# Hybrid block kernel: the output projection's operands stored already split, row loads issued apart from their norms, PSUM sums shared between products, and the last product run row by row

A Trainium2 kernel in Tile, reviewed for correctness before it was run.

## The reference

~~~python
import jax, jax.numpy as jnp
from jax import lax
import numpy as np
D_MODEL = 1024
BATCH = 1
SEQ = 2048
DEPTH = 1
CONV_WIDTH = 3
CONV_DIM = D_MODEL
CONV_GROUPS = 8
SGU_DIM = D_MODEL
SGU_HEADS = 8
SGU_HEAD_DIM = SGU_DIM // SGU_HEADS
CHUNK = 128
N_BRANCHES = 2
D_FF = 4 * D_MODEL
IN_COLS = 3 * CONV_DIM + 2 * SGU_DIM + N_BRANCHES * D_MODEL
EPS = 1e-6
kernel_name = "hybrid_shortconv_chunked_sgu_block"
SPLIT_POINTS = [
    CONV_DIM,
    2 * CONV_DIM,
    3 * CONV_DIM,
    3 * CONV_DIM + SGU_DIM,
    3 * CONV_DIM + 2 * SGU_DIM,
    3 * CONV_DIM + 2 * SGU_DIM + D_MODEL,
]
def rms_norm(x, g):
    xf = x.astype(jnp.float32)
    y = xf * lax.rsqrt(jnp.mean(xf * xf, axis=-1, keepdims=True) + EPS)
    return (y * g.astype(jnp.float32)).astype(x.dtype)
def layer_norm(x, g, b):
    xf = x.astype(jnp.float32)
    mu = jnp.mean(xf, axis=-1, keepdims=True)
    xc = xf - mu
    var = jnp.mean(xc * xc, axis=-1, keepdims=True)
    y = xc * lax.rsqrt(var + EPS) * g.astype(jnp.float32) + b.astype(jnp.float32)
    return y.astype(x.dtype)
def causal_depthwise_conv(z, w):
    seq = z.shape[1]
    zp = jnp.pad(z, ((0, 0), (CONV_WIDTH - 1, 0), (0, 0)))
    y = w[0] * zp[:, 0:seq]
    for k in range(1, CONV_WIDTH):
        y = y + w[k] * zp[:, k:k + seq]
    return y
def chunked_spatial_gating(u, v, w_s, b_s, ln_g, ln_b):
    bsz, seq, _ = v.shape
    n_chunks = seq // CHUNK
    vn = layer_norm(v, ln_g, ln_b).reshape(bsz, n_chunks, CHUNK, SGU_HEADS, SGU_HEAD_DIM)
    causal_mask = jnp.tril(jnp.ones((CHUNK, CHUNK), dtype=w_s.dtype))
    mixed = jnp.einsum('hts,bnshd->bnthd', w_s * causal_mask, vn)
    mixed = mixed + jnp.transpose(b_s)[None, None, :, :, None]
    return u * mixed.reshape(bsz, seq, SGU_DIM)
def setup_inputs(seed: int = 0) -> dict:
    key = jax.random.key(seed)
    ks = jax.random.split(key, 14)
    f32 = jnp.float32
    x = jax.random.normal(ks[0], (BATCH, SEQ, D_MODEL), f32)
    norm_mix = 1.0 + 0.02 * jax.random.normal(ks[1], (DEPTH, D_MODEL), f32)
    w_in = jax.random.normal(ks[2], (DEPTH, D_MODEL, IN_COLS), f32) * D_MODEL ** -0.5
    conv_w = jax.random.normal(ks[3], (DEPTH, CONV_WIDTH, CONV_DIM), f32) * CONV_WIDTH ** -0.5
    sgu_w = jax.random.normal(ks[4], (DEPTH, SGU_HEADS, CHUNK, CHUNK), f32) * CHUNK ** -0.5
    sgu_b = 1.0 + 0.02 * jax.random.normal(ks[5], (DEPTH, SGU_HEADS, CHUNK), f32)
    sgu_ln_g = 1.0 + 0.02 * jax.random.normal(ks[6], (DEPTH, SGU_DIM), f32)
    sgu_ln_b = 0.02 * jax.random.normal(ks[7], (DEPTH, SGU_DIM), f32)
    w_out = jax.random.normal(ks[8], (DEPTH, D_MODEL, D_MODEL), f32) * D_MODEL ** -0.5
    norm_mlp = 1.0 + 0.02 * jax.random.normal(ks[9], (DEPTH, D_MODEL), f32)
    w_ff1 = jax.random.normal(ks[10], (DEPTH, D_MODEL, D_FF), f32) * D_MODEL ** -0.5
    w_ff2 = jax.random.normal(ks[11], (DEPTH, D_FF, D_MODEL), f32) * D_FF ** -0.5
    final_norm = 1.0 + 0.02 * jax.random.normal(ks[12], (D_MODEL,), f32)
    return {
        "x": x, "norm_mix": norm_mix, "w_in": w_in, "conv_w": conv_w,
        "sgu_w": sgu_w, "sgu_b": sgu_b, "sgu_ln_g": sgu_ln_g, "sgu_ln_b": sgu_ln_b,
        "w_out": w_out, "norm_mlp": norm_mlp, "w_ff1": w_ff1, "w_ff2": w_ff2,
        "final_norm": final_norm,
    }
def reference(x, norm_mix, w_in, conv_w, sgu_w, sgu_b, sgu_ln_g, sgu_ln_b,
              w_out, norm_mlp, w_ff1, w_ff2, final_norm):
    for l in range(DEPTH):
        h = rms_norm(x, norm_mix[l])
        proj = jnp.einsum('bsd,dc->bsc', h, w_in[l])
        c_gate, b_gate, a_in, u, v, g_a, g_b = jnp.split(proj, SPLIT_POINTS, axis=-1)
        y_a = b_gate * causal_depthwise_conv(c_gate * a_in, conv_w[l])
        y_b = chunked_spatial_gating(jax.nn.gelu(u), jax.nn.gelu(v), sgu_w[l], sgu_b[l],
                                     sgu_ln_g[l], sgu_ln_b[l])
        merged = jax.nn.sigmoid(g_a) * y_a + jax.nn.sigmoid(g_b) * y_b
        x = x + jnp.einsum('bsd,de->bse', merged, w_out[l])
        h = rms_norm(x, norm_mlp[l])
        hid = jnp.square(jax.nn.relu(jnp.einsum('bsd,df->bsf', h, w_ff1[l])))
        x = x + jnp.einsum('bsf,fd->bsd', hid, w_ff2[l])
    return rms_norm(x, final_norm)
_first_inputs = setup_inputs
def setup_inputs(seed=0):
    import zlib
    import numpy as np
    out = dict(_first_inputs(seed))
    spreads = {}
    factors = {'norm_mix': 2.697,
     'sgu_b': 35.988,
     'sgu_ln_g': 52.123,
     'sgu_ln_b': 54.375,
     'norm_mlp': 12.8,
     'final_norm': 8.237}
    for name, (base, spread) in spreads.items():
        noise = np.random.default_rng([zlib.crc32(name.encode()), seed]).standard_normal(out[name].shape)
        drawn = base * np.exp(spread * noise) if base else spread * noise
        out[name] = __import__('jax').numpy.asarray(drawn.astype(out[name].dtype))
    for name, factor in factors.items():
        out[name] = (out[name] * factor).astype(out[name].dtype)
    return out
_narrow_inputs = setup_inputs
def setup_inputs(seed=0):
    out = dict(_narrow_inputs(seed))
    wider = {'sgu_b': 3.86, 'sgu_ln_g': 4.08, 'sgu_ln_b': 4.08, 'final_norm': 3.21}
    for name, times in wider.items():
        mean = out[name].mean()
        out[name] = (mean + times * (out[name] - mean)).astype(out[name].dtype)
    return out
_drawn_inputs = setup_inputs
def setup_inputs(seed=0):
    import zlib
    import numpy as np
    out = dict(_drawn_inputs(seed))
    spreads = {}
    factors = {}
    for name, (base, spread) in spreads.items():
        noise = np.random.default_rng([zlib.crc32(name.encode()), seed]).standard_normal(out[name].shape)
        drawn = base * np.exp(spread * noise) if base else spread * noise
        out[name] = __import__('jax').numpy.asarray(drawn.astype(out[name].dtype))
    for name, factor in factors.items():
        out[name] = (out[name] * factor).astype(out[name].dtype)
    return out
~~~

## The kernel before

This version passed the check below.

~~~python
from contextlib import ExitStack
import concourse.bass as bass
import concourse.tile as tile
from concourse import mybir
from concourse.masks import make_identity
from concourse._compat import with_exitstack
F32 = mybir.dt.float32
F32R = mybir.dt.float32r
BF16 = mybir.dt.bfloat16
AF = mybir.ActivationFunctionType
ALU = mybir.AluOpType
P = 128
D = 1024
KT = D // P
EPS = 1e-6
HB = 512
BLK = 2 * HB
CH = HB // P
WARM = 20
NF = 32
NPAIR = NF // 2
ORDER = "1674253"
GROUP = {"1": "b", "6": "b", "7": "b", "4": "b", "2": "d", "5": "c", "3": "c"}
ROW_ORDER = "1265734"
QUARTER = {"2": (0, 0), "3": (0, 1), "4": (1, 0), "5": (1, 1)}
ROW_QUARTERS = {
    "1": ((0, 0),), "2": ((0, 0),), "6": ((0, 1),), "5": ((1, 1), (0, 1)),
    "7": ((1, 1),), "3": ((0, 1),), "4": ((1, 0),),
}
C_SEG, B_SEG, A_SEG, U_SEG, V_SEG, GA_SEG, GB_SEG = range(7)
G_MIX, G_MLP, G_CONV, G_LN = 0, 1, 2, 5
@with_exitstack
def hybrid_block_kernel(
    ctx: ExitStack,
    tc: tile.TileContext,
    x: bass.AP,
    norm_mix: bass.AP,
    w_in: bass.AP,
    conv_w: bass.AP,
    sgu_w: bass.AP,
    sgu_b: bass.AP,
    sgu_ln_g: bass.AP,
    sgu_ln_b: bass.AP,
    w_out: bass.AP,
    norm_mlp: bass.AP,
    w_ff1: bass.AP,
    w_ff2: bass.AP,
    final_norm: bass.AP,
    out: bass.AP,
):
    nc = tc.nc
    x, out = x[0], out[0]
    w_in, w_out, w_ff1, w_ff2 = w_in[0], w_out[0], w_ff1[0], w_ff2[0]
    S = x.shape[0]
    NBLK = S // BLK
    H = sgu_w.shape[1]
    lo, hi = slice(0, HB), slice(HB, D)
    def pool(name, bufs, **kw):
        return ctx.enter_context(tc.tile_pool(name=name, bufs=bufs, reuse_waits="tile", **kw))
    const = pool("const", 1)
    stat = pool("stat", 12)
    psum = ctx.enter_context(tc.tile_pool(name="psum", bufs=8, space=bass.MemoryType.PSUM))
    hold = pool("hold", 1)
    wunit = pool("wunit", 4)
    rawq = pool("rawq", 9)
    half = pool("half", 8)
    big = pool("big", 12)
    count = [0]
    def nm(s):
        count[0] += 1
        return f"{s}_{count[0]}"
    def slot(dt=F32):
        return big.tile([P, D], dt, tag="big", name=nm("big"))
    def hf(dt=F32):
        return half.tile([P, HB], dt, tag="hf", name=nm("hf"))
    def rq():
        return rawq.tile([P, HB], F32, tag="rq", name=nm("rq"))
    def wtile():
        return wunit.tile([P, 2, HB], F32R, tag="wu", name=nm("wu"))
    def bank():
        return psum.tile([P, HB], F32, tag="ps", name=nm("ps"))
    def small(n):
        return stat.tile([P, n], F32, tag=f"st{n}", name=nm("st"))
    def held(place, dt=F32R):
        shape = [P, 2, CH, HB] if dt == F32R else [P, CH, D]
        return hold.tile(shape, dt, tag=f"hold{place}", name=nm("hold"))
    def add(o, a, b):
        nc.vector.tensor_tensor(o, a, b, ALU.add)
    def sub(o, a, b):
        nc.vector.tensor_tensor(o, a, b, ALU.subtract)
    def mul(o, a, b):
        nc.vector.tensor_tensor(o, a, b, ALU.mult)
    def copy(o, a):
        nc.scalar.activation(o, a, AF.Copy)
    def split(h, l, src):
        copy(h, src)
        sub(l, src, h.bitcast(F32))
    def split_new(src):
        u = wtile()
        split(u[:, 0, :], u[:, 1, :], src)
        return u
    def passes(ps, stat_of, mov_of, first, last, goes_on=False):
        for n, (a, b) in enumerate(((0, 0), (0, 1), (1, 0))):
            nc.tensor.matmul(
                ps,
                lhsT=stat_of(a),
                rhs=mov_of(b),
                start=first and n == 0,
                stop=last and n == 2,
                skip_group_check=goes_on,
            )
    ident = const.tile([P, P], F32, name="ident")
    make_identity(nc, ident)
    mhalf = const.tile([P, 1], F32, name="mhalf")
    nc.gpsimd.memset(mhalf, -0.5)
    junk = const.tile([P, D], BF16, name="junk")
    vecs = const.tile([P, 6 * KT], F32, name="vecs")
    zt = const.tile([P, 2, 2 + BLK], F32, name="zt")
    tails = const.tile([P, KT, 2], F32, name="tails")
    def dram(name, shape):
        return tc.dram_tile(shape, F32, name=name)
    blocks = range(NBLK)
    x1d = [[dram(f"x1d{b}_{i}", [P, D]) for i in range(2 * CH)] for b in blocks]
    h1d = [{p: dram(f"h1d{b}_{p}", [P, CH, HB]) for p in ORDER + "x"} for b in blocks]
    h2d = [{p: dram(f"h2d{b}_{p}", [P, CH, HB]) for p in ORDER} for b in blocks]
    mixd = [[dram(f"mixd{b}_{h}", [P, BLK]) for h in range(H)] for b in blocks]
    md = [{p: dram(f"md{b}_{p}", [P, CH, HB]) for p in ORDER} for b in blocks]
    hidd = [{p: dram(f"hidd{b}_{p}", [P, NPAIR, HB]) for p in ORDER} for b in blocks]
    sgd = [dram(f"sgd{i}", [P, D]) for i in range(3)]
    def vec(row, k):
        return vecs[:, row * KT + k : row * KT + k + 1]
    def load_vecs():
        rows = const.tile([6 * KT, P], F32, name="vec_rows")
        for n, v in ((G_MIX, norm_mix[0]), (G_MLP, norm_mlp[0]), (G_LN, sgu_ln_g[0])):
            nc.sync.dma_start(
                out=rows[n * KT : (n + 1) * KT, :], in_=v.rearrange("(k p) -> k p", p=P)
            )
        nc.sync.dma_start(
            out=rows[G_CONV * KT : (G_CONV + 3) * KT, :],
            in_=conv_w[0].rearrange("w (k p) -> (w k) p", p=P),
        )
        ps = bank()
        nc.tensor.transpose(ps[:, : 6 * KT], rows, ident[: 6 * KT, : 6 * KT])
        nc.vector.tensor_copy(vecs, ps[:, : 6 * KT])
    def rstd_of(ssq):
        v = small(1)
        nc.vector.tensor_scalar(v, ssq, 1.0 / D, EPS, ALU.mult, ALU.add)
        r = small(1)
        nc.gpsimd.tensor_tensor(r, v, mhalf, ALU.pow)
        return r
    def rms_row(t):
        ssq = small(1)
        nc.scalar.activation(junk, t, AF.Square, accum_out=ssq)
        nc.vector.tensor_scalar(t, t, rstd_of(ssq), None, ALU.mult)
    def quarter_jobs(row_of, g_row, dst, first_too=False):
        st = {}
        def begin(i):
            t = slot()
            nc.sync.dma_start(out=t, in_=row_of(i))
            rms_row(t)
            st[i] = t
        def turned(i):
            t, a = st.pop(i), slot()
            for k0 in (0, CH):
                ps = bank()
                for k in range(CH):
                    nc.tensor.transpose(
                        ps[:, k * P : (k + 1) * P], t[:, (k0 + k) * P : (k0 + k + 1) * P], ident
                    )
                g = vecs[:, g_row * KT + k0 : g_row * KT + k0 + CH]
                nc.vector.tensor_tensor(
                    a[:, k0 * P : (k0 + CH) * P].rearrange("p (k t) -> p k t", k=CH),
                    ps.rearrange("p (k t) -> p k t", k=CH),
                    g.unsqueeze(2).to_broadcast([P, CH, P]),
                    ALU.mult,
                )
            st["a", i] = a
        def sums(r):
            a1, a2 = st.pop(("a", r)), st.pop(("a", r + CH))
            a11, a12, a21, a22 = a1[:, lo], a1[:, hi], a2[:, lo], a2[:, hi]
            def sink(p, a):
                nc.gpsimd.dma_start(out=dst[p][:, r, :], in_=a)
            sink("1", a11)
            s1, s2, s3, s4 = hf(), hf(), hf(), hf()
            add(s1, a21, a22)
            sub(s2, s1, a11)
            sink("6", s2)
            sub(s3, a11, a21)
            sink("7", s3)
            sink("4", a22)
            sink("2", a12)
            sink("5", s1)
            sub(s4, a12, s2)
            sink("3", s4)
            if first_too:
                sink("x", a21)
        return begin, turned, sums
    def quarters(hq, src, p, place=None):
        parts = []
        def load():
            for q in range(2):
                t = slot()
                r = src[p][:, 2 * q : 2 * q + 2, :]
                nc.sync.dma_start(out=t.rearrange("p (r c) -> p r c", r=2), in_=r)
                parts.append(t)
        def prep():
            t = held(place or p)
            for q, part in enumerate(parts):
                a, b = [
                    t[:, e, :, 2 * q * P : 2 * (q + 1) * P].rearrange("p k (r t) -> p r k t", r=2)
                    for e in range(2)
                ]
                split(a, b, part.rearrange("p (r k t) -> p r k t", r=2, k=CH))
            hq[p] = t
        return load, prep
    def step(load, prep, run):
        return {"load": load, "prep": prep, "run": run, "before": []}
    def nothing():
        pass
    def bring(s, load, prep):
        f, g = s["load"], s["prep"]
        s["load"] = lambda: (load(), f())
        s["prep"] = lambda: (prep(), g())
    def drive(steps, loads_ahead, prep_ahead):
        nl, npre = 0, 0
        for s, st in enumerate(steps):
            while nl < min(len(steps), s + loads_ahead + 1):
                steps[nl]["load"]()
                nl += 1
            while npre < min(len(steps), s + prep_ahead + 1):
                steps[npre]["prep"]()
                npre += 1
            for f in st["before"]:
                f()
            st["run"]()
    def weight_sums(p, raw, st, keep):
        b11, b12, b21, b22 = raw
        if p == "6":
            sub(b11, b12, b11)
            sub(b12, b22, b12)
        if p == "6" or (p == "4" and not keep):
            t = hf()
            sub(t, b22, b11)
            st["t2"] = t
        if p == "4":
            sub(st["t2"], b21, st["t2"])
        return {
            "1": b11, "6": st.get("t2"), "7": b12, "4": st.get("t2"),
            "2": b21, "5": b11, "3": b22,
        }[p]
    def pair_steps(hq, cols, sink):
        raw, units, st = [], {}, {}
        def load():
            for n in range(2):
                for k in range(2):
                    t = rq()
                    src = cols[n][k * HB : (k + 1) * HB, :]
                    nc.sync.dma_start(
                        out=t.rearrange("p (k c) -> p k c", k=CH),
                        in_=src.rearrange("(k p) c -> p k c", p=P),
                    )
                    raw.append(t)
        def prep(p):
            b11, b21, b12, b22 = raw
            units[p] = split_new(weight_sums(p, (b11, b12, b21, b22), st, True))
        def run(p):
            first = p in "125"
            if first:
                st[GROUP[p]] = bank()
            ps = st[GROUP[p]]
            u, h = units.pop(p), hq[p]
            for k in range(CH):
                passes(
                    ps,
                    lambda a: u[:, a, k * P : (k + 1) * P],
                    lambda b: h[:, b, k, :],
                    first and k == 0,
                    k == CH - 1,
                    not first,
                )
            if p in "167":
                st["s" + p] = hf()
                copy(st["s" + p], ps)
            else:
                m, n = QUARTER[p]
                sink(m, n, ps, {"2": st["s1"], "3": st["s6"], "5": st["s7"], "4": None}[p])
        return {
            p: step(load if p == "1" else nothing, lambda p=p: prep(p), lambda p=p: run(p))
            for p in ORDER
        }
    def stagger(pairs):
        place = {}
        for i, pr in enumerate(pairs):
            for n, p in enumerate(ORDER):
                place[7 * i + 2 * n + 1] = pr[p]
        return [place[k] for k in sorted(place)]
    def plus(t, ps, addend):
        if addend is None:
            return ps
        add(t, ps, addend)
        return t
    sg = {}
    def load_sgu():
        wt = slot()
        w3 = wt.rearrange("p (h s) -> p h s", h=H)
        nc.sync.dma_start(out=w3, in_=sgu_w[0].rearrange("h t s -> t h s"))
        mask = rq()[:, :P]
        nc.gpsimd.memset(mask, 1.0)
        nc.gpsimd.affine_select(
            out=mask,
            in_=mask,
            pattern=[[-1, P]],
            compare_op=ALU.is_ge,
            fill=0.0,
            base=0,
            channel_multiplier=1,
        )
        for h in range(H):
            mul(w3[:, h, :], w3[:, h, :], mask)
        sg["w3"] = w3
    def turn_sgu():
        w3 = sg.pop("w3")
        sg["w"] = []
        for q in range(H // 4):
            t = slot(F32R)
            t4 = t.rearrange("p (h a t) -> p h a t", h=4, a=2)
            ps = bank()
            for i in range(4):
                nc.tensor.transpose(ps[:, i * P : (i + 1) * P], w3[:, 4 * q + i, :], ident)
            ps3 = ps.rearrange("p (h t) -> p h t", h=4)
            copy(t4[:, :, 0, :], ps3)
            sub(t4[:, :, 1, :], ps3, t4[:, :, 0, :].bitcast(F32))
            nc.gpsimd.dma_start(out=sgd[q], in_=t.bitcast(F32))
            sg["w"].append(t)
    def sgu_product(h, parts):
        ps = bank()
        for c in range(2):
            o = ps[:, c * 2 * P : (c + 1) * 2 * P]
            r = sg["w"][(h + c) // 4][:, (h + c) % 4 * 2 * P : ((h + c) % 4 + 1) * 2 * P]
            for n, part in enumerate(parts):
                nc.tensor.matmul(o, lhsT=part(h + c), rhs=r, start=n == 0, stop=n == 1)
        return ps.rearrange("p (c a t) -> p c a t", c=2, a=2)
    def sgu_bias():
        lnb, t = slot(), slot()
        nc.sync.dma_start(out=lnb, in_=sgu_ln_b[0].partition_broadcast(P))
        nc.sync.dma_start(out=t, in_=sgu_b[0].rearrange("h t -> (h t)").partition_broadcast(P))
        bh, bl = slot(F32R), slot(F32R)
        split(bh, bl, lnb)
        parts = [lambda g, v=v: v[:, g * P : (g + 1) * P] for v in (bh, bl)]
        for h in range(0, H, 2):
            p4 = sgu_product(h, parts)
            th = t[:, h * P : (h + 2) * P].rearrange("p (c t) -> p c t", c=2)
            add(th, p4[:, :, 0, :], th)
            add(th, p4[:, :, 1, :], th)
        nc.gpsimd.dma_start(out=sgd[2], in_=t)
        sg["bias"] = t
    def reload_sgu():
        sg["w"] = []
        for q in range(2):
            t = slot(F32R)
            nc.sync.dma_start(out=t.bitcast(F32), in_=sgd[q])
            sg["w"].append(t)
        sg["bias"] = slot()
        nc.sync.dma_start(out=sg["bias"], in_=sgd[2])
    def ln_jobs(blk, m, gv, sums):
        st = {}
        def norm(i):
            t = gv[i]
            mu, nmu, ssq = small(1), small(1), small(1)
            add(mu, sums[:, 2 * i : 2 * i + 1], sums[:, 2 * i + 1 : 2 * i + 2])
            nc.vector.tensor_scalar(nmu, mu, -1.0 / D, None, ALU.mult)
            nc.vector.tensor_scalar(t, t, nmu, None, ALU.add)
            nc.scalar.activation(junk, t, AF.Square, accum_out=ssq)
            nc.vector.tensor_scalar(t, t, rstd_of(ssq), None, ALU.mult)
            vh, vl = slot(F32R), slot(F32R)
            split(vh, vl, t)
            gv[i] = None
            st[i] = (vh, vl)
        def mix(i, q):
            vh, vl = st[i]
            t = hf()
            t3 = t.rearrange("p (h t) -> p h t", h=4)
            for c in (0, 2):
                h = 4 * q + c
                parts = [lambda g, v=v: v[:, g * P : (g + 1) * P] for v in (vh, vl)]
                p4 = sgu_product(h, parts)
                for e in range(2):
                    g, o = vec(G_LN, h + e), t3[:, c + e, :]
                    b = sg["bias"][:, (h + e) * P : (h + e + 1) * P]
                    nc.vector.scalar_tensor_tensor(o, p4[:, e, 1, :], g, b, ALU.mult, ALU.add)
                    nc.vector.scalar_tensor_tensor(o, p4[:, e, 0, :], g, o, ALU.mult, ALU.add)
                    c0 = m * HB + i * P
                    nc.gpsimd.dma_start(out=mixd[blk][h + e][:, c0 : c0 + P], in_=o)
            if q == 1:
                st.pop(i)
        return norm, mix
    def v_steps(blk, hq, done):
        steps = []
        for m in range(2):
            st = {}
            for h in range(2):
                for k in range(KT):
                    def load(k=k, h=h, r=[]):
                        t = rq()
                        c0 = V_SEG * D + h * HB
                        nc.sync.dma_start(out=t, in_=w_in[k * P : (k + 1) * P, c0 : c0 + HB])
                        return t
                    box = {}
                    def prep(box=box):
                        box["u"] = split_new(box.pop("raw"))
                    def run(m=m, h=h, k=k, box=box, st=st):
                        if h == 0 and k == 0:
                            st["gv"], st["sums"] = [None] * CH, small(2 * CH)
                        if k == 0:
                            st["banks"] = [bank() for _ in range(CH)]
                        u = box.pop("u")
                        a_of = hq[("12", "x4")[m][k // CH]]
                        for i in range(CH):
                            passes(
                                st["banks"][i],
                                lambda a: a_of[:, a, k % CH, i * P : (i + 1) * P],
                                lambda b: u[:, b, :],
                                k == 0,
                                k == KT - 1,
                            )
                        if k < KT - 1:
                            return
                        for i in range(CH):
                            if h == 0:
                                st["gv"][i] = slot()
                            nc.scalar.activation(
                                st["gv"][i][:, h * HB : (h + 1) * HB],
                                st["banks"][i],
                                AF.Gelu_apprx_tanh,
                                accum_out=st["sums"][:, 2 * i + h : 2 * i + h + 1],
                            )
                        if h == 1:
                            done(m, st["gv"], st["sums"])
                    steps.append(
                        step(lambda f=load, box=box: box.update(raw=f()), prep, run)
                    )
        return steps
    def in_steps(blk, hq):
        pairs = []
        for j in range(CH):
            st = {}
            def tok(m):
                return slice(m * HB, (m + 1) * HB)
            def ztok(m):
                return slice(2 + m * HB, 2 + (m + 1) * HB)
            def start(j=j, st=st):
                st["cs"] = [slot() for _ in range(2)]
                for n in range(2):
                    if blk == 0:
                        nc.gpsimd.memset(zt[:, n, 0:2], 0.0)
                    else:
                        nc.gpsimd.tensor_copy(zt[:, n, 0:2], tails[:, j + CH * n, :])
            def c_sink(m, n, ps, a, st=st):
                o = st["cs"][n][:, tok(m)]
                if a is None:
                    copy(o, ps)
                else:
                    add(o, ps, a)
            def a_sink(m, n, ps, a, j=j, st=st):
                z, c = zt[:, n, ztok(m)], st["cs"][n][:, tok(m)]
                mul(z, plus(z, ps, a), c)
                if (m, n) == QUARTER[ORDER[-1]]:
                    st.pop("cs")
                    st["y"] = [slot() for _ in range(2)]
                    for e in range(2):
                        y, k = st["y"][e], j + CH * e
                        nc.scalar.activation(
                            y, zt[:, e, 0:BLK], AF.Copy, scale=vec(G_CONV, k)
                        )
                        for w in (1, 2):
                            nc.vector.scalar_tensor_tensor(
                                y, zt[:, e, w : w + BLK], vec(G_CONV + w, k), y, ALU.mult, ALU.add
                            )
                        if blk + 1 < NBLK:
                            nc.gpsimd.tensor_copy(tails[:, k, :], zt[:, e, BLK : BLK + 2])
            def b_sink(m, n, ps, a, st=st):
                y = st["y"][n][:, tok(m)]
                mul(y, y, plus(hf() if a is not None else None, ps, a))
            def gate(act, name, last, m, n, ps, a, j=j, st=st):
                if name == "gate" and name not in st:
                    st[name] = [slot() for _ in range(2)]
                    st["fresh"] = 4
                o = st[name][n][:, tok(m)]
                if name == "gate" and st["fresh"]:
                    st["fresh"] -= 1
                    nc.scalar.activation(o, plus(o, ps, a), act)
                    return
                t = hf()
                nc.scalar.activation(t, plus(t, ps, a), act)
                mul(o, o, t)
                if last and (m, n) == QUARTER[ORDER[-1]]:
                    finish(j, st)
            def load_mix(j=j, st=st):
                st["mix"] = [slot() for _ in range(2)]
                for n in range(2):
                    nc.gpsimd.dma_start(out=st["mix"][n], in_=mixd[blk][j + CH * n])
            def finish(j, st):
                y1, y2 = st.pop("y")
                for g, m, y in zip(st.pop("gate"), st["mix"], (y1, y2)):
                    mul(g, g, m)
                    add(y, y, g)
                m1, m2 = st.pop("mix")
                a11, a21, a12, a22 = y1[:, lo], y1[:, hi], y2[:, lo], y2[:, hi]
                s1, s2, s3, s4 = m1[:, lo], m1[:, hi], m2[:, lo], m2[:, hi]
                add(s1, a21, a22)
                sub(s3, a11, a21)
                sub(s2, s1, a11)
                sub(s4, a12, s2)
                for p, src in zip(ORDER, (a11, s2, s3, a22, a12, s1, s4)):
                    nc.gpsimd.dma_start(out=md[blk][p][:, j, :], in_=src)
            def u_gate(*a, last, j=j, st=st, gate=gate):
                gate(AF.Gelu_apprx_tanh, "gate", last, *a)
            def ga_gate(*a, last, gate=gate):
                gate(AF.Sigmoid, "y", last, *a)
            def gb_gate(*a, last, gate=gate):
                gate(AF.Sigmoid, "gate", last, *a)
            def with_last(f, last):
                return lambda m, n, ps, a: f(m, n, ps, a, last=last)
            if j % 2 == 0:
                order = [
                    (C_SEG, c_sink), (A_SEG, a_sink), (U_SEG, with_last(u_gate, False)),
                    (B_SEG, b_sink), (GA_SEG, with_last(ga_gate, False)),
                    (GB_SEG, with_last(gb_gate, True)),
                ]
            else:
                order = [
                    (C_SEG, c_sink), (A_SEG, a_sink), (GB_SEG, with_last(gb_gate, False)),
                    (B_SEG, b_sink), (GA_SEG, with_last(ga_gate, False)),
                    (U_SEG, with_last(u_gate, True)),
                ]
            for n, (seg, sink) in enumerate(order):
                cols = [
                    w_in[:, seg * D + (j + CH * e) * P : seg * D + (j + CH * e + 1) * P]
                    for e in range(2)
                ]
                pr = pair_steps(hq, cols, sink)
                if n == 0:
                    pr["4"]["before"].append(start)
                if n == 4:
                    pr["7"]["before"].append(load_mix)
                pairs.append(pr)
        return stagger(pairs)
    def row_steps(a_src, w, rows_of, nk, i0, x1, places, finish):
        wrows, hid, banks, units, hraw = ({}, {}), {}, {}, {}, {}
        np_ = (nk + CH - 1) // CH
        def load(p, n):
            if p in "12":
                e = "12".index(p)
                if n % CH == 0:
                    wrows[e][n // CH] = held(places[e][n // CH], F32)
                r0 = rows_of(i0 + n)[e]
                nc.sync.dma_start(out=wrows[e][n // CH][:, n % CH, :], in_=w[r0 : r0 + P, :])
            t = rq()
            nc.sync.dma_start(out=t, in_=a_src[p][:, i0 + n, :])
            hraw[p, n] = t
        def prep(p, n):
            if n % CH == 0:
                hid[p, n // CH] = held(places[2]())
            h = hid[p, n // CH]
            split(h[:, 0, n % CH, :], h[:, 1, n % CH, :], hraw.pop((p, n)))
            w1 = wrows[0][n // CH][:, n % CH, :]
            raw = (w1[:, lo], w1[:, hi], None, None)
            if p != "1":
                w2 = wrows[1][n // CH][:, n % CH, :]
                raw = raw[:2] + (w2[:, lo], w2[:, hi])
            units[p, n] = split_new(weight_sums(p, raw, {}, False))
        def run(p, n):
            first = p in "1253"
            if n == 0:
                banks[p] = [bank() for _ in range(CH)] if first else banks["1"]
            u = units.pop((p, n))
            h = hid[p, n // CH]
            for r in range(CH):
                passes(
                    banks[p][r],
                    lambda a: h[:, a, n % CH, r * P : (r + 1) * P],
                    lambda b: u[:, b, :],
                    first and n == 0,
                    n == nk - 1,
                    not first,
                )
            if n < nk - 1:
                return
            for r in range(CH):
                for m, c in ROW_QUARTERS[p]:
                    t = x1[r + m * CH][:, c * HB : (c + 1) * HB]
                    add(t, banks[p][r], t)
                    if p in "2734":
                        finish(r + m * CH, c)
        return [
            step(
                lambda p=p, n=n: load(p, n),
                lambda p=p, n=n: prep(p, n),
                lambda p=p, n=n: run(p, n),
            )
            for p in ROW_ORDER
            for n in range(nk)
        ]
    def rows_in(x1, src, m, place=None):
        t = None if place is None else held(place, F32)
        for i in range(CH):
            x1[m * CH + i] = slot() if t is None else t[:, i, :]
            nc.sync.dma_start(out=x1[m * CH + i], in_=src(m * CH + i))
    def rotate(names):
        k = [0]
        def nxt():
            k[0] += 1
            return names[(k[0] - 1) % len(names)]
        return nxt
    def out_steps(blk, w_at, nxt, rows_at):
        x1, halves = [None] * (2 * CH), set()
        def finish(i, h):
            if (i, 1 - h) in halves:
                nc.gpsimd.dma_start(out=x1d[blk][i], in_=x1[i])
                x1[i] = None
            halves.add((i, h))
        steps = row_steps(
            md[blk], w_out, lambda i: (i * P, (i + CH) * P), CH, 0, x1, (w_at[0], w_at[1], nxt), finish
        )
        r0 = blk * BLK
        for m in range(2):
            steps[(1, 6)[m]]["before"].append(
                lambda m=m: rows_in(
                    x1, lambda i: x[r0 + i * P : r0 + (i + 1) * P, :], m, rows_at[m]
                )
            )
        return steps
    def ff1_steps(blk, hq):
        def one(i):
            st = {}
            def sink(m, n, ps, a):
                if not st:
                    st["m"] = [slot(), slot()]
                t = st["m"][n][:, m * HB : (m + 1) * HB]
                nc.scalar.activation(t, plus(t, ps, a), AF.Relu)
                nc.scalar.activation(t, t, AF.Square)
                if (m, n) != QUARTER[ORDER[-1]]:
                    return
                m1, m2 = st["m"]
                a11, a21, a12, a22 = m1[:, lo], m1[:, hi], m2[:, lo], m2[:, hi]
                s12, s34 = slot(), slot()
                s1, s2, s3, s4 = s12[:, lo], s12[:, hi], s34[:, lo], s34[:, hi]
                add(s1, a21, a22)
                sub(s3, a11, a21)
                sub(s2, s1, a11)
                sub(s4, a12, s2)
                for p, src in zip(ORDER, (a11, s2, s3, a22, a12, s1, s4)):
                    nc.gpsimd.dma_start(out=hidd[blk][p][:, i, :], in_=src)
            return sink
        return stagger(
            [
                pair_steps(
                    hq, [w_ff1[:, (2 * i + n) * P : (2 * i + n + 1) * P] for n in range(2)], one(i)
                )
                for i in range(NPAIR)
            ]
        )
    def ff2_steps(blk, nxt):
        x1, fs = [None] * (2 * CH), {}
        sums = {}
        def finish(i, h):
            if not sums:
                sums["t"] = small(2 * CH)
                sums["fin"] = slot()
                nc.sync.dma_start(out=sums["fin"], in_=final_norm.partition_broadcast(P))
            fin = sums["fin"]
            t = x1[i]
            th = t[:, h * HB : (h + 1) * HB]
            ssq = small(1)
            nc.scalar.activation(junk[:, :HB], th, AF.Square, accum_out=ssq)
            mul_fin = lambda: mul(th, th, fin[:, h * HB : (h + 1) * HB])
            if i not in fs:
                fs[i] = sums["t"][:, i : i + 1]
                nc.vector.tensor_scalar(fs[i], ssq, 1.0 / D, EPS, ALU.mult, ALU.add)
                mul_fin()
                return
            v, r = small(1), small(1)
            nc.vector.scalar_tensor_tensor(v, ssq, 1.0 / D, fs[i], ALU.mult, ALU.add)
            nc.gpsimd.tensor_tensor(r, v, mhalf, ALU.pow)
            mul_fin()
            r0 = blk * BLK + i * P
            nc.scalar.activation(t[:, lo], t[:, lo], AF.Copy, scale=r)
            nc.scalar.dma_start(out=out[r0 : r0 + P, lo], in_=t[:, lo])
            nc.vector.tensor_scalar(t[:, hi], t[:, hi], r, None, ALU.mult)
            nc.scalar.dma_start(out=out[r0 : r0 + P, hi], in_=t[:, hi])
        steps = []
        for chunk in range(2):
            nk = NPAIR // 2
            steps += row_steps(
                hidd[blk],
                w_ff2,
                lambda i: (2 * i * P, (2 * i + 1) * P),
                nk,
                chunk * nk,
                x1,
                ("14", "25", nxt),
                finish if chunk == 1 else lambda i, h: None,
            )
        for m in range(2):
            steps[(4, 12)[m]]["before"].append(
                lambda m=m: rows_in(x1, lambda i: x1d[blk][i], m)
            )
        return steps
    wz = wtile()
    nc.vector.memset(wz.bitcast(F32), 0.0)
    ps = bank()
    for _ in range(WARM):
        nc.tensor.matmul(ps, lhsT=wz[:, 0, :P], rhs=wz[:, 0, :], start=True, stop=True)
    hqs = [{} for _ in blocks]
    h0, first = hqs[0], {}
    def first_rows(m):
        t = held("67"[m], F32)
        for i in range(CH):
            r0 = m * HB + i * P
            nc.sync.dma_start(out=t[:, i, :], in_=x[r0 : r0 + P, :])
        first["rows", m] = t
    def first_norm(m):
        for i in range(CH):
            rms_row(first["rows", m][:, i, :])
    def first_turn(m, k):
        t = first["rows", m]
        p = ("12", "x4")[m][k // CH]
        if k % CH == 0:
            h0[p] = held("3" if p == "x" else p)
        ps = bank()
        for i in range(CH):
            nc.tensor.transpose(ps[:, i * P : (i + 1) * P], t[:, i, k * P : (k + 1) * P], ident)
        g = vec(G_MIX, k)
        hh, hl = h0[p][:, 0, k % CH, :], h0[p][:, 1, k % CH, :]
        nc.scalar.activation(hh, ps, AF.Copy, scale=g)
        nc.vector.scalar_tensor_tensor(hl, ps, g, hh.bitcast(F32), ALU.mult, ALU.subtract)
        if m == 0:
            a = hf()
        else:
            if k % 2 == 0:
                first["pair"] = slot()
            a = first["pair"][:, (k % 2) * HB : (k % 2 + 1) * HB]
        nc.scalar.activation(a, ps, AF.Copy, scale=g)
        first[p, k % CH] = a
    def first_sums(k):
        a11, a12, a21, a22 = [first.pop((p, k)) for p in "12x4"]
        add(a22, a21, a22)
        sub(a21, a11, a21)
        sub(a11, a22, a11)
        sub(a12, a12, a11)
        first["4", k] = a12
        for p, a in (("6", a11), ("7", a21), ("5", a22)):
            if k == 0:
                h0[p] = held(p)
            split(h0[p][:, 0, k, :], h0[p][:, 1, k, :], a)
    def first_last():
        h0["3"] = held("3")
        for k in range(CH):
            split(h0["3"][:, 0, k, :], h0["3"][:, 1, k, :], first.pop(("4", k)))
    first_rows(0)
    load_vecs()
    late = {}
    def done(blk):
        def f(m, gv, sums):
            late[blk, m] = ln_jobs(blk, m, gv, sums)
        return f
    def at(steps, n, f):
        steps[n]["before"].append(f)
    def at_jobs(steps, n0, every, lag, jobs):
        begin, turned, sums = jobs
        for n in range(2 * CH):
            i = n // 2 + CH * (n % 2)
            s = n0 + int(n * every)
            at(steps, s, lambda i=i: begin(i))
            at(steps, s + lag, lambda i=i: turned(i))
            if n % 2:
                at(steps, s + lag + 1, lambda r=n // 2: sums(r))
    def at_mixes(steps, n0, every, lag, jobs_of):
        for i in range(CH):
            at(steps, n0 + i * every, lambda i=i: jobs_of()[0](i))
            for q in range(2):
                at(steps, n0 + i * every + lag + q, lambda i=i, q=q: jobs_of()[1](i, q))
    phases = []
    def weave(steps):
        if phases:
            tail, head = phases[-4:], steps[:4]
            phases[-4:] = [f for ab in zip(tail, head) for f in ab]
            phases.extend(steps[4:])
        else:
            phases.extend(steps)
    for blk in blocks:
        hq = hqs[blk]
        v, inn = v_steps(blk, hq, done(blk)), in_steps(blk, hq)
        if blk == 0:
            for k in range(2, KT):
                at(v, k - 1, lambda k=k: first_turn(0, k))
            at(v, 1, lambda: first_rows(1))
            at(v, 2, lambda: load_sgu())
            at(v, 6, lambda: first_norm(1))
            at(v, 7, turn_sgu)
            at(v, 9, sgu_bias)
            for k in range(KT):
                at(v, 10 + k // 2, lambda k=k: first_turn(1, k))
            for k in range(CH):
                at(v, 15 + 3 * k, lambda k=k: first_sums(k))
            at(inn, 4, first_last)
        else:
            at(v, 0, reload_sgu)
            for n, (p, place) in enumerate((("1", None), ("2", None), ("x", "3"), ("4", None))):
                bring(v[n * 4 + (n > 1) * 8], *quarters(hq, h1d[blk], p, place))
            for n, p in enumerate("675"):
                bring(v[19 + 3 * n], *quarters(hq, h1d[blk], p))
            bring(inn[5], *quarters(hq, h1d[blk], "3"))
        at_mixes(v, 17, 3, 4, lambda blk=blk: late[blk, 0])
        at_mixes(inn, 4, 2, 4, lambda blk=blk: late[blk, 1])
        if blk + 1 < NBLK:
            r0 = (blk + 1) * BLK
            jobs = quarter_jobs(
                lambda i, r0=r0: x[r0 + i * P : r0 + (i + 1) * P, :], G_MIX, h1d[blk + 1], True
            )
            at_jobs(inn, 44, 11, 8, jobs)
        weave(v)
        weave(inn)
    def h2_jobs(blk):
        return quarter_jobs(lambda i: x1d[blk][i], G_MLP, h2d[blk])
    hqs = [{} for _ in blocks]
    nxt_g = rotate("673")
    outs = [
        out_steps(0, "16", rotate("7425"), (None, None)),
        out_steps(1, "74", rotate("3162162"), ("5", "3")),
    ]
    ff1s = [ff1_steps(blk, hqs[blk]) for blk in blocks]
    for blk in blocks:
        for n, p in enumerate(ORDER):
            load, prep = quarters(hqs[blk], h2d[blk], p)
            s = ff1s[blk][(0, 1, 2, 3, 4, 6, 8)[n]]
            if blk == 0:
                at(outs[1], min(27, 20 + n), load)
                bring(s, nothing, prep)
            elif n < 2:
                at(ff1s[0], 7 * NPAIR - 10 + n, load)
                bring(s, nothing, prep)
            else:
                bring(s, load, prep)
    begin, turned, sums = h2_jobs(0)
    for n, s in enumerate((8, 9, 10, 11, 16, 17, 18, 19)):
        i = n // 2 + CH * (n % 2)
        at(outs[1], (2, 3, 5, 6, 10, 11, 12, 13)[n], lambda i=i: begin(i))
        at(outs[1], s, lambda i=i: turned(i))
        if n % 2:
            at(outs[1], s, lambda r=n // 2: sums(r))
    at_jobs(ff1s[0], 16, 10, 6, h2_jobs(1))
    for ph in outs + ff1s + [ff2_steps(blk, nxt_g) for blk in blocks]:
        weave(ph)
    first_norm(0)
    for k in range(2):
        first_turn(0, k)
    drive(phases, 8, 3)
_INS = [
    "x", "norm_mix", "w_in", "conv_w", "sgu_w", "sgu_b", "sgu_ln_g", "sgu_ln_b",
    "w_out", "norm_mlp", "w_ff1", "w_ff2", "final_norm",
]
def kernel(**inputs):
    import numpy as _np
    import concourse.bacc as _bacc
    import concourse.tile as _tile
    from concourse.bass_utils import run_bass_kernel_spmd as _run
    nc = _bacc.Bacc(
        "TRN2", target_bir_lowering=False, num_devices=1, dynamic_dma_scratch_size=1024
    )
    arrays, args = {}, []
    for name in _INS:
        a = _np.ascontiguousarray(inputs[name])
        arrays[f"in_{name}_dram"] = a
        args.append(
            nc.dram_tensor(
                f"in_{name}_dram", a.shape, mybir.dt.from_np(a.dtype), kind="ExternalInput"
            ).ap()
        )
    shape = tuple(inputs["x"].shape)
    args.append(nc.dram_tensor("out_dram", shape, F32, kind="ExternalOutput").ap())
    with _tile.TileContext(nc) as tc:
        with tc.manual_schedule(engines={mybir.EngineType.PE, mybir.EngineType.SP}):
            hybrid_block_kernel(tc, *args)
    r = _run(nc, [arrays], core_ids=[0])
    return r.results[0]["out_dram"]
~~~

## The change

The change takes work off the critical stretches around the output projection and the final store. The seven operand sums of the merged activations are split into float32r high and low parts once, stored that way in `md`, and loaded straight into the held operand tiles. Row loads for the quarter jobs become a separate `load`, issued several steps before `begin`, so DMA latency is hidden from the norm. Where PSUM allows, product 3 accumulates on product 5's banks and one vector add is saved; in the very last product the final four k-tiles run row by row so that output rows leave earlier.

~~~diff
--- before.py
+++ after.py
@@ -123,9 +123,9 @@
     x1d = [[dram(f"x1d{b}_{i}", [P, D]) for i in range(2 * CH)] for b in blocks]
     h1d = [{p: dram(f"h1d{b}_{p}", [P, CH, HB]) for p in ORDER + "x"} for b in blocks]
     h2d = [{p: dram(f"h2d{b}_{p}", [P, CH, HB]) for p in ORDER} for b in blocks]
     mixd = [[dram(f"mixd{b}_{h}", [P, BLK]) for h in range(H)] for b in blocks]
-    md = [{p: dram(f"md{b}_{p}", [P, CH, HB]) for p in ORDER} for b in blocks]
+    md = [{p: dram(f"md{b}_{p}", [P, 2, CH, HB]) for p in ORDER} for b in blocks]
     hidd = [{p: dram(f"hidd{b}_{p}", [P, NPAIR, HB]) for p in ORDER} for b in blocks]
     sgd = [dram(f"sgd{i}", [P, D]) for i in range(3)]
     def vec(row, k):
         return vecs[:, row * KT + k : row * KT + k + 1]
@@ -153,13 +153,13 @@
         nc.scalar.activation(junk, t, AF.Square, accum_out=ssq)
         nc.vector.tensor_scalar(t, t, rstd_of(ssq), None, ALU.mult)
     def quarter_jobs(row_of, g_row, dst, first_too=False):
         st = {}
+        def load(i):
+            st[i] = slot()
+            nc.sync.dma_start(out=st[i], in_=row_of(i))
         def begin(i):
-            t = slot()
-            nc.sync.dma_start(out=t, in_=row_of(i))
-            rms_row(t)
-            st[i] = t
+            rms_row(st[i])
         def turned(i):
             t, a = st.pop(i), slot()
             for k0 in (0, CH):
                 ps = bank()
@@ -193,9 +193,9 @@
             sub(s4, a12, s2)
             sink("3", s4)
             if first_too:
                 sink("x", a21)
-        return begin, turned, sums
+        return load, begin, turned, sums
     def quarters(hq, src, p, place=None):
         parts = []
         def load():
             for q in range(2):
@@ -511,9 +511,11 @@
                 sub(s3, a11, a21)
                 sub(s2, s1, a11)
                 sub(s4, a12, s2)
                 for p, src in zip(ORDER, (a11, s2, s3, a22, a12, s1, s4)):
-                    nc.gpsimd.dma_start(out=md[blk][p][:, j, :], in_=src)
+                    t = slot(F32R).rearrange("p (a c) -> p a c", a=2)
+                    split(t[:, 0, :], t[:, 1, :], src)
+                    nc.gpsimd.dma_start(out=md[blk][p][:, :, j, :], in_=t.bitcast(F32))
             def u_gate(*a, last, j=j, st=st, gate=gate):
                 gate(AF.Gelu_apprx_tanh, "gate", last, *a)
             def ga_gate(*a, last, gate=gate):
                 gate(AF.Sigmoid, "y", last, *a)
@@ -544,9 +546,11 @@
                 if n == 4:
                     pr["7"]["before"].append(load_mix)
                 pairs.append(pr)
         return stagger(pairs)
-    def row_steps(a_src, w, rows_of, nk, i0, x1, places, finish):
+    def row_steps(
+        a_src, w, rows_of, nk, i0, x1, places, finish, is_split=False, free=False, late=False
+    ):
         wrows, hid, banks, units, hraw = ({}, {}), {}, {}, {}, {}
         np_ = (nk + CH - 1) // CH
         def load(p, n):
             if p in "12":
@@ -554,45 +558,62 @@
                 if n % CH == 0:
                     wrows[e][n // CH] = held(places[e][n // CH], F32)
                 r0 = rows_of(i0 + n)[e]
                 nc.sync.dma_start(out=wrows[e][n // CH][:, n % CH, :], in_=w[r0 : r0 + P, :])
+            if is_split:
+                if n == 0:
+                    hid[p, 0] = held(places[2]())
+                nc.sync.dma_start(out=hid[p, 0].bitcast(F32)[:, :, n, :], in_=a_src[p][:, :, n, :])
+                return
             t = rq()
             nc.sync.dma_start(out=t, in_=a_src[p][:, i0 + n, :])
             hraw[p, n] = t
         def prep(p, n):
-            if n % CH == 0:
-                hid[p, n // CH] = held(places[2]())
-            h = hid[p, n // CH]
-            split(h[:, 0, n % CH, :], h[:, 1, n % CH, :], hraw.pop((p, n)))
+            if not is_split:
+                if n % CH == 0:
+                    hid[p, n // CH] = held(places[2]())
+                h = hid[p, n // CH]
+                split(h[:, 0, n % CH, :], h[:, 1, n % CH, :], hraw.pop((p, n)))
             w1 = wrows[0][n // CH][:, n % CH, :]
             raw = (w1[:, lo], w1[:, hi], None, None)
             if p != "1":
                 w2 = wrows[1][n // CH][:, n % CH, :]
                 raw = raw[:2] + (w2[:, lo], w2[:, hi])
             units[p, n] = split_new(weight_sums(p, raw, {}, False))
         def run(p, n):
-            first = p in "1253"
+            first = p in ("1253" if free else "125")
             if n == 0:
-                banks[p] = [bank() for _ in range(CH)] if first else banks["1"]
-            u = units.pop((p, n))
-            h = hid[p, n // CH]
-            for r in range(CH):
+                banks[p] = [bank() for _ in range(CH)] if first else banks["3" if p in "53" else "1"]
+                if p == "5":
+                    banks["3"] = banks[p]
+            def tile(r, n):
+                u, h = units[p, n], hid[p, n // CH]
                 passes(
                     banks[p][r],
                     lambda a: h[:, a, n % CH, r * P : (r + 1) * P],
                     lambda b: u[:, b, :],
                     first and n == 0,
                     n == nk - 1,
                     not first,
                 )
-            if n < nk - 1:
-                return
-            for r in range(CH):
-                for m, c in ROW_QUARTERS[p]:
+            def read(r):
+                for m, c in ROW_QUARTERS[p] if free or p != "5" else ((1, 1),):
                     t = x1[r + m * CH][:, c * HB : (c + 1) * HB]
                     add(t, banks[p][r], t)
                     if p in "2734":
                         finish(r + m * CH, c)
+            if late and p == "4" and n >= nk - CH:
+                r = n - (nk - CH)
+                for k in range(nk - CH, nk):
+                    tile(r, k)
+                read(r)
+                return
+            for r in range(CH):
+                tile(r, n)
+            units.pop((p, n))
+            if n == nk - 1:
+                for r in range(CH):
+                    read(r)
         return [
             step(
                 lambda p=p, n=n: load(p, n),
                 lambda p=p, n=n: prep(p, n),
@@ -611,17 +632,26 @@
         def nxt():
             k[0] += 1
             return names[(k[0] - 1) % len(names)]
         return nxt
-    def out_steps(blk, w_at, nxt, rows_at):
+    def out_steps(blk, w_at, nxt, rows_at, free):
         x1, halves = [None] * (2 * CH), set()
         def finish(i, h):
             if (i, 1 - h) in halves:
                 nc.gpsimd.dma_start(out=x1d[blk][i], in_=x1[i])
                 x1[i] = None
             halves.add((i, h))
         steps = row_steps(
-            md[blk], w_out, lambda i: (i * P, (i + CH) * P), CH, 0, x1, (w_at[0], w_at[1], nxt), finish
+            md[blk],
+            w_out,
+            lambda i: (i * P, (i + CH) * P),
+            CH,
+            0,
+            x1,
+            (w_at[0], w_at[1], nxt),
+            finish,
+            is_split=True,
+            free=free,
         )
         r0 = blk * BLK
         for m in range(2):
             steps[(1, 6)[m]]["before"].append(
@@ -699,8 +729,9 @@
                 chunk * nk,
                 x1,
                 ("14", "25", nxt),
                 finish if chunk == 1 else lambda i, h: None,
+                late=chunk == 1 and blk + 1 == NBLK,
             )
         for m in range(2):
             steps[(4, 12)[m]]["before"].append(
                 lambda m=m: rows_in(x1, lambda i: x1d[blk][i], m)
@@ -766,12 +797,13 @@
         return f
     def at(steps, n, f):
         steps[n]["before"].append(f)
     def at_jobs(steps, n0, every, lag, jobs):
-        begin, turned, sums = jobs
+        load, begin, turned, sums = jobs
         for n in range(2 * CH):
             i = n // 2 + CH * (n % 2)
             s = n0 + int(n * every)
+            at(steps, s - 4, lambda i=i: load(i))
             at(steps, s, lambda i=i: begin(i))
             at(steps, s + lag, lambda i=i: turned(i))
             if n % 2:
                 at(steps, s + lag + 1, lambda r=n // 2: sums(r))
@@ -825,10 +857,10 @@
         return quarter_jobs(lambda i: x1d[blk][i], G_MLP, h2d[blk])
     hqs = [{} for _ in blocks]
     nxt_g = rotate("673")
     outs = [
-        out_steps(0, "16", rotate("7425"), (None, None)),
-        out_steps(1, "74", rotate("3162162"), ("5", "3")),
+        out_steps(0, "16", rotate("7425"), (None, None), False),
+        out_steps(1, "74", rotate("3162162"), ("5", "3"), True),
     ]
     ff1s = [ff1_steps(blk, hqs[blk]) for blk in blocks]
     for blk in blocks:
         for n, p in enumerate(ORDER):
@@ -841,12 +873,13 @@
                 at(ff1s[0], 7 * NPAIR - 10 + n, load)
                 bring(s, nothing, prep)
             else:
                 bring(s, load, prep)
-    begin, turned, sums = h2_jobs(0)
-    for n, s in enumerate((8, 9, 10, 11, 16, 17, 18, 19)):
+    load, begin, turned, sums = h2_jobs(0)
+    for n, s in enumerate((9, 9, 10, 11, 17, 17, 18, 19)):
         i = n // 2 + CH * (n % 2)
-        at(outs[1], (2, 3, 5, 6, 10, 11, 12, 13)[n], lambda i=i: begin(i))
+        at(outs[1], (1, 2, 2, 3, 8, 9, 10, 10)[n], lambda i=i: load(i))
+        at(outs[1], (4, 5, 5, 6, 12, 12, 13, 13)[n], lambda i=i: begin(i))
         at(outs[1], s, lambda i=i: turned(i))
         if n % 2:
             at(outs[1], s, lambda r=n // 2: sums(r))
     at_jobs(ff1s[0], 16, 10, 6, h2_jobs(1))
~~~

## The check

The check is the build for the chip, then a run in the instruction-level simulator with its race detector on. The run must end, and the outputs must be finite and agree with the reference within bounds. The ways it can end:

A. it passes
B. a data race: two accesses to the same memory (SBUF, PSUM or DRAM) that nothing orders, a PSUM bank conflict among them
C. a semaphore race: a wait that different increments can meet, or an increment or clear that is not ordered with a wait and can change what the wait sees
D. deadlock or hang: instructions wait on each other for ever, whether the build finds the cycle, the simulator stops, or the run times out
E. NaN or inf turns up in an output or on the way
F. wrong values: finite, but they differ from the reference by more than the check allows
G. a read of memory that was never written or still holds another tile's data, or an access out of bounds
H. the build refuses the kernel: no space, an operand or instruction that the hardware rules do not allow, or a check of the builder such as low-precision accumulation
I. the chip stops the program with an error

## The review, before the run

**Split operands in `md`.** The new DRAM tile is `[P, 2, CH, HB]`. `finish` writes `md[blk][p][:, :, j, :]` from a `[P, 2, 512]` view bitcast to F32, so the DMA does not cast. `row_steps` reads the same slice into `hid[p, 0].bitcast(F32)[:, :, n, :]`. `reload_sgu` already feeds float32r matmuls from an F32 DMA this way. Shapes agree and `nk == CH`, so one held tile is enough. Safe.

**Slots of `big` (12).** At `finish`, y, gate and mix hold six. Gate is dead before the splits, and each split tile dies at its own DMA. In `inn`, a load four steps early makes the job share at most four, so 6 + 4 = 10. Around the join with `v` of block 1 the count reaches 11, as before. Safe.

**Held places, now claimed eight steps ahead.** Number the woven steps with G as the fourth from last step of `inn`, so `outs[0]` step 0 is G+1.
- Place 7 for product 1 is requested at G-7, while its old tile is read until G-2. SP waits, but every load up to step G is already issued.
- In `outs[1]`, place 1 for product 2 is requested at G+28. The old `wrows` tile is last read in the prep at G+31, and the loads up to G+35 are out.

These are stalls, not cycles; the old version had such inversions too.

**PSUM.** With `free=False`, products 1 and 5 hold all eight banks from product 5 to product 3. No `turned` hook falls in `outs[0]` or `ff2`. `outs[1]`, which has transposes at steps 9 to 11 and 17 to 19, passes `True`. Product 3 starts without a clear on banks whose written bits product 5 set, so it adds, as the Trainium skill's "PSUM — Partial Sum Buffer" page describes. The sum P5+P3 goes to quarter (0,1) once; P5 alone goes to (1,1). Correct.

**`late`.** At n = 4 the preps up to n = 7 are emitted, which is exactly four `wu` tiles, and none is allocated later. Each row sees k = 4..7 and the stop flag on k = 7. Correct.

**Row loads of `h2_jobs(0)`.** This place deserves the least trust. The source is `x1d[0][i]`, and the order is n = 0,1,2,3 → i = 0,4,1,5. The new hooks are `(1, 2, 2, 3, 8, 9, 10, 10)[n]`, so row 4 is loaded before step 2 of `outs[1]`.

`weave` zips the last four steps of `outs[0]` with the first four of `outs[1]`: o24, u0, o25, u1, o26, u2, o27, u3. Rows 4 to 7 get quarter (1,1) at product 7 and quarter (1,0) at product 4. Their `nc.gpsimd.dma_start(out=x1d[blk][i], in_=x1[i])` is therefore emitted only in the run of o27.

The hook of u2 runs before o27, so `load(4)` is emitted while `x1d[0][4]` has no writer. Dependencies follow code order: no read-after-write edge exists, and the later store is at most made to wait for the load. SP keeps program order under the manual schedule, so nothing repairs it.

The old code issued row 4 at step 3, after o27. Row 0 at step 1 and row 1 at step 2 are safe, since product 3 at o23 stores rows 0 to 3. Row 5 at step 3 is just after o27. Only row 4 is early.

The DRAM bytes are unwritten, hence NaN in the simulator. If the read itself is not refused, `rms_row` spreads NaN through `h2d[0]` into block 0's output.

**Other early loads.** `at_jobs(ff1s[0], 16, 10, 6, ...)` loads from step 12, well after u27. The `inn` jobs read the input x. Safe.

Chances: A 2, B 1, C 1, D 5, E 25, F 2, G 59, H 4, I 1.

Forecast: G

## The result

The version produced NaN or inf.

~~~text
NonfiniteError: x1d0_4_98 has 131072 nan elements, 100%
~~~

## The repair

A later version passed the same check. Against the failing version:

~~~diff
--- before.py
+++ after.py
@@ -877,8 +877,8 @@
     load, begin, turned, sums = h2_jobs(0)
     for n, s in enumerate((9, 9, 10, 11, 17, 17, 18, 19)):
         i = n // 2 + CH * (n % 2)
-        at(outs[1], (1, 2, 2, 3, 8, 9, 10, 10)[n], lambda i=i: load(i))
-        at(outs[1], (4, 5, 5, 6, 12, 12, 13, 13)[n], lambda i=i: begin(i))
+        at(outs[1], (2, 4, 4, 5, 8, 9, 10, 10)[n], lambda i=i: load(i))
+        at(outs[1], (4, 6, 6, 7, 12, 12, 13, 13)[n], lambda i=i: begin(i))
         at(outs[1], s, lambda i=i: turned(i))
         if n % 2:
             at(outs[1], s, lambda r=n // 2: sums(r))
~~~

## Why

**The fault** is one entry in the row-load schedule for block 0's second norm: `at(outs[1], (1, 2, 2, 3, 8, 9, 10, 10)[n], lambda i=i: load(i))`. With `i = n // 2 + CH * (n % 2)`, n = 1 gives i = 4, so row tile 4 is loaded by a hook before step 2 of `outs[1]`.

**Where that hook falls.** `outs[0]` has seven products of four steps, numbered o0 to o27; call the steps of `outs[1]` u0, u1 and so on. `weave` interleaves the last four steps of one phase with the first four of the next:

o24, u0, o25, u1, o26, u2, o27, u3, u4 …

`drive` runs a step's `before` hooks just ahead of its `run`. So `load(4)` is traced after o26 and before o27.

**When row 4 is stored.** `finish` stores a row only when both its halves have arrived.
- Rows 4 to 7 get quarter (1,1) at the end of product 7, which is o19.
- They get quarter (1,0) at the end of product 4, the last in `ROW_ORDER`, which is o27. Their `nc.gpsimd.dma_start(out=x1d[blk][i], in_=x1[i])` is therefore traced in the run of o27.

**The result.** The read of `x1d[0][4]` comes before its only write in code order. Dependencies follow that order, so no edge makes the load wait for the store, and SP is manually scheduled in program order. The load reads a DRAM tile nobody has written, which the simulator has filled with NaN. The tile is 128 × 1024 = 131072 elements, the count in "x1d0_4_98 has 131072 nan elements, 100%". The tensor named is block 0, row tile 4.

The other hooks in that list were legal. Rows 0 and 1 are complete at the end of product 3 (o23) and are loaded at u1 and u2. Row 5 is loaded at u3, just after o27. The earlier version fetched row 4 inside `begin` at u3, also just after o27. Splitting `load` from `begin` and moving it one step ahead carried it over the store.

**The repair.** The new list is `(2, 4, 4, 5, 8, 9, 10, 10)`. Its second entry, 4, moves row 4's load to u4, after o27, so the store is traced first and Tile can order the read after it. This cures the fault; the check is not weakened.

The other changed load entries (row 0 from 1 to 2, row 1 from 2 to 4, row 5 from 3 to 5) were not needed for order. The new `begin` entries `(4, 6, 6, 7, …)` keep the norm some steps behind its load: with the load at 4, the old `begin(4)` at 5 would still have come after it. The smallest change, the second load entry from 2 to 3, is not run.

**Not settled.** The message does not name the instruction at which the tensor was inspected. Since the run stopped there, this version alone says nothing about later values. The repaired version keeps the split `md`, the shared PSUM sums and the `late` path, and passed.

## On a chip

By the code it would do harm: the load has no wait on the store that fills `x1d[0][4]`, so the kernel would normalise whatever bytes that DRAM tile held, and block 0's second norm and feed-forward would use wrong data for that row tile, which `sums` also mixes with row tile 0, perhaps with no error raised. The Trainium skill's "DMA: Bandwidth & Descriptors" page says only a wait on the first DMA's completion semaphore orders a dependent one; no chip run is shown.

## The review in hindsight

The review found the cause: the deciding step was to write out the weave as "o24, u0, o25, u1, o26, u2, o27, u3" and place row 4's store in o27 against its load at u2. It also named the tile that the tool later printed.

It forecast G, and the result was E. The slip was in ranking how the fault would show. It wrote "The DRAM bytes are unwritten, hence NaN in the simulator" and then treated a refused read as the likelier first event. `x1d` gives every row its own `dram(f"x1d{b}_{i}", [P, D])`, with no earlier tile in that list. Here the never-written F32 DRAM tile reads as NaN, so its own sentence pointed to a non-finite report. It also expected NaN to surface through `rms_row` and `h2d[0]`, while the tool named the source tile itself.

## What to carry to other kernels

When a load is split off and moved earlier, find the step that writes its source and compare the two positions in the final emitted order, after any interleaving of phases, not by step numbers within one phase. In a framework that takes dependencies from code order, a read traced before its only write gets no wait on that write. Check each row of such a schedule separately: here seven of the eight were legal and one was a step too early. Never-written memory in this simulator holds NaN, and a 100% count over one whole tensor is a reason to look first for a write that is missing or traced too late, though arithmetic can also give it.
